# A change to a kernel

A Trainium2 kernel in raw Bass. Each change is traced through the code before it is run; then its result is given, and at the end why.

## The inputs

From the reference program:

~~~python
D_MODEL = 1024
BATCH = 1
SEQ = 256
DEPTH = 2
CHUNK = 64
HEAD_DIM = 64
D_POOL = D_MODEL // 4
POOL_WINDOWS = (2, 4, 8, 16)
N_POOL_GROUPS = len(POOL_WINDOWS)
POOL_GROUP = D_POOL // N_POOL_GROUPS
D_CHUNK = 3 * D_MODEL // 8
N_CHUNK_HEADS = D_CHUNK // HEAD_DIM
LEFT_CHUNKS = 8
BAND = (LEFT_CHUNKS + 1) * CHUNK
REL_CLIP = 128
D_SB = D_MODEL - D_POOL - D_CHUNK
N_SB_HEADS = D_SB // HEAD_DIM
SB_BLOCK = 128
D_IN = D_POOL + 3 * D_CHUNK + 3 * D_SB
D_FF = ((8 * D_MODEL // 3 + 127) // 128) * 128
N_EXPERTS = 8
TOP_K = 2
D_FF_EXPERT = D_FF
N_DENSE = (DEPTH + 1) // 2
N_MOE = DEPTH // 2
ALPHA = (2.0 * DEPTH) ** 0.25
BETA = (8.0 * DEPTH) ** -0.25
LN_EPS = 1e-5
RMS_EPS = 1e-6
NEG_INF = -1e30
GRID_W = 64
BLOCK = 128
NA_HEADS = 8
NA_ROW_K = 8
NA_COL_K = 16
SW_Q_HEADS = 8
SW_KV_HEADS = 2
SW_WINDOW = 128
DIFF_HEADS = 4
N_BRANCH = 3
BRANCH_W = 512
D_FF_2 = 2816
ROPE_THETA = 10000.0
EPS = 1e-6
NEG = -1e30
A_W = NA_HEADS * HEAD_DIM
B_QW = SW_Q_HEADS * HEAD_DIM
def setup_inputs(seed=0):
    out = dict(first_inputs(seed))
    for name, value in second_inputs(seed + 1).items():
        if name != "x":
            out[name + "_2"] = value
    return out
def setup_inputs(seed=0):
    import zlib
    import numpy as np
    out = dict(_drawn_inputs(seed))
    spreads = {}
    factors = {'pool_scale': 3.155, 'sw_sink_2': 8.0, 'diff_lambda_k1_2': 4.998, 'ffn2_post_g_2': 2.706}
    for name, (base, spread) in spreads.items():
        noise = np.random.default_rng([zlib.crc32(name.encode()), seed]).standard_normal(out[name].shape)
        drawn = base * np.exp(spread * noise) if base else spread * noise
        out[name] = __import__('jax').numpy.asarray(drawn.astype(out[name].dtype))
    for name, factor in factors.items():
        out[name] = (out[name] * factor).astype(out[name].dtype)
    return out
~~~

## The kernel

This version passes the check below. Parts that the changes do not touch are left out, as marked.

~~~python
import math
from contextlib import ExitStack
import numpy as np
import concourse.bass as bass
from concourse import mybir
F32 = mybir.dt.float32
F32R = mybir.dt.float32r
I32 = mybir.dt.int32
U32 = mybir.dt.uint32
BF16 = mybir.dt.bfloat16
ALU = mybir.AluOpType
ACT = mybir.ActivationFunctionType
AX_X = mybir.AxisListType.X
P = 128
D = 1024
S = 256
TT = S // P
KD = D // P
HD = 64
N_LAYERS = 2
FF = 2816
FCH = 256
N_FCH = FF // FCH
N_EXPERTS = 8
# ... lines 25 to 32 left out
D_IN = 2560
# ... lines 34 to 38 left out
RMS_EPS = 1e-6
# ... lines 40 to 97 left out
    earlier = np.broadcast_to(np.tril(np.ones((8, 8)), -1).reshape(1, 64), (P, 64))
    return {"c_slots": slots.astype(np.float32), "c_tokens": np.ascontiguousarray(tokens, dtype=np.float32), "c_masks": masks, "c_causal": causal, "c_rope": rope, "c_pool": pool.astype(np.float32),
            "c_ident": np.eye(P, dtype=np.float32), "c_earlier": np.ascontiguousarray(earlier, dtype=np.float32)}
class Chunk:
    def __init__(self, half, rest):
        self.half, self.rest = half, rest
    def at(self, base):
        return self.half * 2 + (self.rest + base)
    def turns(self, first):
        return self.half + (self.rest // 2 + first)
    def next(self, n=1):
        return Chunk(self.half, self.rest + n)
# ... lines 110 to 115 left out
def program(nc, a, out):
    with ExitStack() as ctx:
        def sb(name, shape, dt=F32):
            return ctx.enter_context(nc.sbuf_tensor(name, shape, dt))
        def sem(name):
            return ctx.enter_context(nc.semaphore(name))
# ... lines 122 to 130 left out
        rows = sb("rows", [P, TT, D_IN])
        raw_a = sb("raw_a", [P, 2, 4096])
        hi_a = sb("hi_a", [P, 2, 4096], F32R)
        lo_a = sb("lo_a", [P, 2, 4096], F32R)
        with nc.sbuf_tensor("mixb", [P, TT, 3072], F32) as mixb:
            pass
        with nc.sbuf_tensor("lo_b", [P, 2, 2048], F32R) as lo_b:
            pass
# ... lines 139 to 146 stand in the diff
        vec = sb("vec", [P, 2, D])
        qkT = sb("qkT", [P, 2, 512])
        with nc.sbuf_tensor("raw_c", [P, 2048], F32) as raw_c:
            pass
        sc = sb("sc", [P, 2, TT, S])
        pT = sb("pT", [P, 2, TT, S])
        bias = sb("bias", [P, 2, TT, S])
        mask = sb("mask", [P, TT, S])
        ident = sb("ident", [P, P])
        rope = sb("rope", [P, 2, TT, HD])
        pre_g = sb("pre_g", [P, 3 * N_LAYERS * KD])
        stat = sb("stat", [P, 256])
        earlier = sb("earlier", [P, 64])
# ... lines 160 to 166 left out
        ss = stat[:, 0:8]
# ... lines 168 to 172 left out
        pre_rstd = stat[:, 152:154]
# ... lines 174 to 177 left out
        esink = stat[:, 48:56].rearrange("p (s t) -> p s t", t=TT)
        rsum = stat[:, 56:64].rearrange("p (s t) -> p s t", t=TT)
        logit = stat[:, 64:80].rearrange("p (t e) -> p t e", t=TT)
        top = stat[:, 80:82]
        rank = stat[:, 208:224].rearrange("p (t e) -> p t e", t=TT)
        gates = stat[:, 104:120].rearrange("p (t e) -> p t e", t=TT)
        gsum = stat[:, 120:122]
# ... lines 185 to 190 stand in the diff
        slot_of = stat[:, 176:192].rearrange("p (t e) -> p t e", t=TT)
        most = stat[:, 192:193]
# ... lines 193 to 195 left out
        before_op = bias[:, 0, 0, P:2 * P]
        any_op = bias[:, 0, 1, 0:P]
# ... lines 198 to 203 stand in the diff
        def places(which):
            return tp[:, which // 2, 8 * which:8 * which + 8]
        def pick(odd):
            return (hT_hi, hT_lo)[odd][:, 2, :]
        def put(odd):
            return (hT_hi, hT_lo)[odd][:, 3, :]
        acc = ctx.enter_context(nc.psum_tensor("acc", [P, 4, 512], F32))
        pp = ctx.enter_context(nc.psum_tensor("pp", [P, TT, 512], F32))
        tp = ctx.enter_context(nc.psum_tensor("tp", [P, 2, 512], F32))
# ... lines 213 to 236 left out
        s_blo = sem("s_blo")
        s_bused = sem("s_bused")
# ... lines 239 to 244 stand in the diff
        s_gained = sem("s_gained")
        s_thi = sem("s_thi")
        s_tlo = sem("s_tlo")
# ... lines 248 to 254 left out
        s_pre = sem("s_pre")
# ... lines 256 to 333 left out
        block = ctx.enter_context(nc.Block())
# ... lines 335 to 505 left out
        def _(pe):
# ... lines 507 to 536 left out
                    turn_tile(0, src, n["rows"] + 1, n["g"], n["lo"])
# ... lines 538 to 557 left out
            def products(out_ap, ks, ts, wh, wl):
                ks = list(ks)
                if n["fresh"]:
# ... lines 561 to 571 left out
                    ks = ks[4:]
# ... lines 573 to 588 left out
            def wait_pp():
                if n["ppa"]:
                    pe.wait_ge(s_ppa, n["ppa"])
                if n["ppv"]:
                    pe.wait_ge(s_ppv, n["ppv"])
            def turn_ahead(g, lo):
                turn_tile(0, x, n["rows"] + 1, g, lo)
                n["ahead"] = 1
            def project_out(width, chunks):
                pe.wait_ge(s_accfree, n["acc"]) if n["acc"] else None
                for j in range(chunks):
                    slot = take_a()
                    wh = hi_a[:, slot, 0:KD * width].rearrange("p (k n) -> p k n", k=KD)
                    wl = lo_a[:, slot, 0:KD * width].rearrange("p (k n) -> p k n", k=KD)
                    for tt in range(TT):
                        wait_tile(tt)
                        for h in range(width // 512):
                            cs = slice(h * 512, (h + 1) * 512)
                            ks, ts = list(range(KD)), slice(tt * P, (tt + 1) * P)
                            if tt == 1 and j + 1 == chunks:
# ... lines 609 to 611 left out
                                ks = ks[6:]
# ... lines 613 to 629 left out
            def gather(e, count):
                turn_pick(e, count)
                one_hot, bank = pick(e.odd), 2 * e.odd
                for k in range(KD):
                    ks = slice(k * P, (k + 1) * P)
# ... lines 635 to 643 left out
            def scatter(tt, bank, odd, halves=(0, 1)):
                lhs = put(odd)[:, tt * P:(tt + 1) * P]
                for h in halves:
                    cs = slice(512 * h, 512 * (h + 1))
                    for part, src in enumerate((y_hi, y_lo)):
# ... lines 649 to 657 stand in the diff
                    wl = lo_a[:, slot, :].rearrange("p (g k n) -> p g k n", g=2, k=KD)
                    pe.wait_ge(s_ahi, a0 + 1)
                    wait_pp()
                    for h in range(2):
                        pe.wait_ge((s_ghifront, s_ghi)[h], 1)
                        for k in range(4 * h, 4 * h + 4):
                            nc.tensor.matmul(pp[:, 0, :], uT_hi[:, k, 0:P], wh[:, :, k, :], start=(k == 0), stop=False,
                                             skip_group_check=True)
                    for h in range(2):
                        pe.wait_ge((s_glofront, s_glo)[h], 1)
                        for k in range(4 * h, 4 * h + 4):
                            nc.tensor.matmul(pp[:, 0, :], uT_lo[:, k, 0:P], wh[:, :, k, :], start=False, stop=False,
                                             skip_group_check=True)
# ... lines 671 to 674 left out
                    mm.then_inc(s_pp, TT)
                def gate_up(c, e, j):
                    if sparse and isinstance(j, int) and j == 0 and is_first(e):
# ... lines 678 to 680 left out
                    pe.wait_ge(s_alo, c.at(a0 + 1))
                    opening = experts == 1 and isinstance(j, int) and j == 1
                    if c.rest == 0:
# ... lines 684 to 696 stand in the diff
                                      lambda k: wh[:, :, k, :], lambda k: wl[:, :, k, :])
                        mm.then_inc(s_pp, TT // tiles)
                def turn(c):
                    bank = (g0 + c.rest) % 2
                    pe.wait_ge(s_ppv, c.half * 4 + (2 * c.rest + 2 + ppv0))
                    pe.wait_ge(s_tlo, c.at(lo0 - 1))
# ... lines 703 to 709 stand in the diff
                    pe.wait_ge(s_blo, c.at(b0 + 1))
                    pe.wait_ge(s_tlo, c.at(lo0 + 1))
                def part(c, kk, tt, e, j, halves=(0, 1)):
                    slot = (b0 - 1 + c.rest) % 2
                    first = isinstance(j, int) and j == 0 and kk == 0 and (sparse or is_first(e))
                    last = isinstance(j, int) and j == N_FCH - 1 and kk == 1 and (sparse or experts == 1 or is_last(e))
                    bank = 2 * e.odd if sparse else 2 * tt
                    hb = hi_c if slot and not sparse or is_last_rows(e, j) and sparse else hi_b
                    k, ts = (slot, slice(kk * P, (kk + 1) * P)) if sparse else (2 * slot + kk,
                                                                                slice(tt * P, (tt + 1) * P))
                    for h in halves:
                        cs = slice(kk * 1024 + h * 512, kk * 1024 + (h + 1) * 512)
                        mm = split3(acc[:, bank + h, :], hT_hi[:, k, ts], hT_lo[:, k, ts], hb[:, cs],
                                    lo_b[:, slot, cs], first, last)
                    return mm
# ... lines 725 to 730 left out
                def head():
                    gate_up(Chunk(0, 0), Expert(0, 0), 0)
                    if experts > 1:
                        turn(Chunk(0, 0))
                def side_b(c, e, j):
                    if not sparse and isinstance(j, int) and j == 0 and is_first(e):
# ... lines 737 to 746 stand in the diff
                        part(c, 0, 0, e, j)
                        turn(c.next())
# ... lines 749 to 754 stand in the diff
                    if j == 1 and not is_last(e):
                        turn_pick(Expert(None, 1 - e.odd), e.index + 2)
# ... lines 757 to 765 left out
                def tail(c, e, j):
# ... lines 767 to 782 left out
                    for tt in range(TT):
                        if experts == 1 and tt == 1:
                            part(Chunk(c.half, c.rest - 1), 1, 1, e, j - 1).then_inc(s_bused, 1)
                        for h in range(2):
# ... lines 787 to 806 stand in the diff
                maps = MAPS[kind]
                items = maps // 2 if kind == "diff" else maps
                per = maps // items
                vw = 128 if kind == "diff" else HD
                m0, i0, tq0 = n["map"], n["item"], n["qkT"]
# ... lines 812 to 821 left out
                def qk(m):
                    M = m0 + m
# ... lines 824 to 914 left out
            slot = [0]
# ... lines 916 to 921 stand in the diff
                    for _ in range(count):
# ... lines 923 to 929 left out
                        if what == "out":
                            bank, ks, cs = half, range(4), slice(512 * half, 512 * half + 512)
                            pe.wait_ge(s_tlo, turned[tt])
                        else:
                            bank, ks, cs = tt, range(4 * half, 4 * half + 4), slice(0, width)
                            wait_tile(tt)
                        if (what == "out" or half == 0) and fill_free[bank] is not None:
                            pe.wait_ge(*fill_free[bank])
                        depth = 4 if what == "out" else KD
                        wh = hi_a[:, slot[0], 0:depth * width].rearrange("p (k n) -> p k n", k=depth)
                        wl = lo_a[:, slot[0], 0:depth * width].rearrange("p (k n) -> p k n", k=depth)
# ... lines 941 to 960 left out
                def turn(src, c0, tt):
                    n["lo"] += 1
                    group([(kk * P, src[:, tt, c0 + kk * P:c0 + (kk + 1) * P]) for kk in range(4)],
                          (s_tlo, n["lo"]), 0)
                    n["g"] += 1
                    turned[tt] = n["lo"]
# ... lines 967 to 1104 left out
                def turn(tt, k0, bank):
                    n["rows"] += 1
                    n["lo"] += 1
                    n["g"] += 1
                    turned[tt, k0] = n["lo"]
                    pe.wait_ge(s_rows, n["rows"])
                    src = [t[:, tt, (k0 + kk) * P:(k0 + kk + 1) * P] for kk in range(4)]
                    if bank is not None:
                        group([(kk * P, src[kk]) for kk in range(4)], (s_tlo, n["lo"]), bank)
                        return
                    pe.wait_ge(*fill_free[0])
                    for kk in range(4):
                        mm = nc.tensor.transpose(pp[:, 0, kk * P:(kk + 1) * P], src[kk], ident[:, :])
                    mm.then_inc(s_tps, 1)
                    fill_free[0] = (s_tlo, n["lo"])
# ... lines 1120 to 1254 left out
            for i in range(N_LAYERS):
                transpose_rows(x, at=6, idle=0 if i else 8)
                first_mixer(i)
                transpose_rows(x, at=KD if i else 6, idle=16 if i else 4)
# ... lines 1259 to 1261 left out
                else:
                    ffn(1)
            for l in range(N_LAYERS):
# ... lines 1265 to 1275 stand in the diff
            landed = [-16, -16]
            n["b"], n["bu"] = 1, 2
            landed_b = [0, 0]
            def hi_chunk_a(freed=None):
# ... lines 1280 to 1284 left out
                nc.scalar.activation(hi_a[:, slot, :], raw_a[:, slot, :], ACT.Copy).then_inc(s_ahi, 1)
                n["a"] += 1
            def hi_tile(tt, gained=False):
                for g in range(2):
# ... lines 1289 to 1293 left out
                    else:
                        act.wait_ge(s_tps, n["g"])
                        src = tp[:, (n["g"] - 1) % 2, :]
                    nc.scalar.activation(uT_hi[:, 4 * g:4 * g + 4, tt * P:(tt + 1) * P],
                                         src.rearrange("p (k s) -> p k s", k=4), ACT.Copy).then_inc(s_thi, 1)
            def hi_turned(tt):
                n["g"] += 1
                act.wait_ge(s_tps, n["g"])
                nc.scalar.activation(hT_hi[:, :, tt * P:(tt + 1) * P], tp[:, 0, :].rearrange("p (k s) -> p k s", k=4),
                                     ACT.Copy).then_inc(s_thi, 1)
# ... lines 1304 to 1329 left out
            def gathered_opening():
# ... lines 1331 to 1335 left out
                nc.scalar.activation(put(0), pp[:, 1, 0:S], ACT.Copy)
            def split_y(odd):
                nc.scalar.activation(y_hi[:, :].rearrange("p (h c) -> p h c", h=2), acc[:, 2 * odd:2 * odd + 2, :],
                                     ACT.Copy).then_inc(s_yhi, 1)
            def split_y_half(odd, h):
                nc.scalar.activation(y_hi[:, 512 * h:512 * h + 512], acc[:, 2 * odd + h, :], ACT.Copy) \
                  .then_inc(s_yhi, 1)
# ... lines 1343 to 1348 stand in the diff
                    if final and isinstance(c.half, int) and c.at(0) >= last - 1:
                        return
                    slot = (a1 + c.rest) % 2
                    if part == 0:
                        act.wait_ge(s_al[slot], c.turns(0) * 32 + (base[slot] + 32))
# ... lines 1354 to 1371 stand in the diff
                        act.wait_ge(s_bl[slot], c.turns(0) * 16 + (base_b[slot] + 16))
                    else:
                        act.wait_ge(s_blast, 16)
                    nc.scalar.activation(dst[:, :], raw_b[:, slot, :] if src is None else src, ACT.Copy) \
                      .then_inc(s_bhi, 1)
                def last_rows(c):
                    act.wait_ge(s_bused, c.at(bu0 - 1))
                    hi_rows(c, hi_c if (b0 - 1 + c.rest) % 2 else hi_b)
                def down_side(c, src=None):
                    slot = (b0 - 1 + c.rest) % 2
                    hi_hidden(c)
                    act.wait_ge(s_bused, c.at(bu0 if sparse else bu0 - 1))
                    hi_rows(c, hi_c if slot and not sparse else hi_b, src)
                def head():
                    if sparse:
                        nc.scalar.activation(stat[:, 146:147], zcol, ACT.Silu)
                    if scaled:
                        n["pre"] += 1
                        act.wait_ge(s_pre, n["pre"])
                    body(Chunk(0, 0), Expert(0, 0), None)
                def body(c, e, j):
# ... lines 1393 to 1405 left out
                    if experts == 1 and isinstance(j, int) and j == N_FCH - 1:
# ... lines 1407 to 1409 left out
                        hi_hidden(c)
# ... lines 1411 to 1416 stand in the diff
                    if sparse and isinstance(j, int) and j == 0:
                        act.wait_ge(s_bused, c.at(bu0))
                        split_y(1 - e.odd)
                    if sparse and isinstance(j, int) and j == 4 and not is_last(e):
# ... lines 1421 to 1432 left out
                        landed_b[(b0 - 1 + c) % 2] += 16
# ... lines 1434 to 1441 stand in the diff
                    for d in src.shape[1:]:
# ... lines 1443 to 1449 left out
                    if n["ss"]:
                        act.wait_ge(s_ss, n["ss"])
# ... lines 1452 to 1454 left out
            def soft_exp(m, kind):
                M = n["m0"] + m
# ... lines 1457 to 1471 left out
            def sb_sigmoids(m):
                M = n["m0"] + m
# ... lines 1474 to 1477 left out
            def attend(kind, between, behind, item, turned=None):
# ... lines 1479 to 1482 left out
                def pair():
                    n["g"] += 1
                    act.wait_ge(s_tps, n["g"])
                    nc.scalar.activation(qkT[:, n["qkT"] % 2, :], tp[:, 0, :], ACT.Copy).then_inc(s_qkT, 1)
# ... lines 1487 to 1774 left out
        def _(dve):
            n = Tally()
            def link(ins):
                n["dve"] += 1
                ins.then_inc(s_dve, 1)
                dve.wait_ge(s_dve, n["dve"])
# ... lines 1781 to 1797 left out
            def lo_tile(tt, gained=False):
                for g in range(2):
# ... lines 1800 to 1803 left out
                    ks, ts = slice(4 * g, 4 * g + 4), slice(tt * P, (tt + 1) * P)
# ... lines 1805 to 1814 left out
            def lo_halves(size=4096, parts=(0, 1)):
# ... lines 1816 to 1819 left out
                for part in parts:
                    dve.wait_ge(*((s_ahalf, n["half"]), (s_ahi, n["a"]))[part])
                    cs = slice(part * size // 2, (part + 1) * size // 2)
                    ins = nc.vector.tensor_tensor(lo_a[:, slot, cs], raw_a[:, slot, cs],
                                                  hi_a[:, slot, cs].bitcast(F32), ALU.subtract)
                    if part:
                        ins.then_inc(s_alo, 1)
# ... lines 1827 to 1834 left out
            def wait_pre():
                n["pre"] += 1
                dve.wait_ge(s_pre, n["pre"])
            def write_pick(e, count):
                for tt in range(TT):
                    ins = nc.vector.tensor_scalar(pick(e.odd)[:, tt * P:(tt + 1) * P], slot_ids,
                                                  slot_of[:, tt, bass.ds(count, 1)], None, ALU.is_equal)
                ins.then_inc(s_pick, 1)
# ... lines 1843 to 1862 left out
            def split_y(odd, count):
                dve.wait_ge(s_yhi, count)
                nc.vector.tensor_tensor(y_lo[:, :].rearrange("p (h c) -> p h c", h=2), acc[:, 2 * odd:2 * odd + 2, :],
                                        y_hi[:, :].rearrange("p (h c) -> p h c", h=2).bitcast(F32),
                                        ALU.subtract).then_inc(s_ylo, 1)
            def split_y_half(odd, count, h):
                dve.wait_ge(s_yhi, count)
                cs = slice(512 * h, 512 * h + 512)
                nc.vector.tensor_tensor(y_lo[:, cs], acc[:, 2 * odd + h, :], y_hi[:, cs].bitcast(F32), ALU.subtract) \
                  .then_inc(s_ylo, 1)
            def merge(tt, bank, e):
                dve.wait_ge(s_merged, e * 2 + 1)
                o = merged[:, tt, :].rearrange("p (h c) -> p h c", h=2)
                nc.vector.scalar_tensor_tensor(out=o, in0=acc[:, bank:bank + 2, :],
                                               scalar=gates[:, tt, bass.ds(e, 1)], in1=o, op0=ALU.mult,
# ... lines 1878 to 1886 stand in the diff
                def lo_next(c, part):
                    if final and isinstance(c.half, int) and c.at(0) >= N_FCH - 2:
                        return
                    slot = (a1 + c.rest) % 2
                    dve.wait_ge((s_ahalf, s_ahi)[part], c.at((half0, a1)[part] + 1))
                    cs = slice(part * 2048, (part + 1) * 2048)
                    ins = nc.vector.tensor_tensor(lo_a[:, slot, cs], raw_a[:, slot, cs],
# ... lines 1894 to 1907 stand in the diff
                                                                 scalar=gates[:, tt, bass.ds(e.index, 1)],
                                                                 in1=u, op0=ALU.mult, op1=ALU.mult)
                        ins.then_inc(s_ppv, TT // tiles)
# ... lines 1911 to 1919 stand in the diff
                    dve.wait_ge(s_bhi, c.at(b0 + 1))
# ... lines 1921 to 1923 left out
                    if own:
                        dve.wait_ge(s_bused, c.at(bu0 - 1))
                        src = raw_c[:, :]
                    nc.vector.tensor_tensor(lo_b[:, slot, :], src, hb[:, :].bitcast(F32),
                                            ALU.subtract).then_inc(s_blo, 1)
# ... lines 1929 to 1981 left out
                n["a"] += k
# ... lines 1983 to 1989 stand in the diff
                return rest
            def norm_sum(tt, sparse=False, factor=ALPHA):
                bank = 2 - 2 * tt if sparse else 2 * tt
                for h in range(2):
                    dve.wait_ge((s_accfront, s_acc)[h][tt], n["acc"])
                    o, y = x[:, tt, 512 * h:512 * h + 512], acc[:, bank + h, :]
                    total = (sm, smb)[h][:, tt:tt + 1]
                    if sparse:
                        ins = nc.vector.scalar_tensor_tensor(out=o, in0=y, scalar=gates[:, tt, N_EXPERTS - 1:N_EXPERTS],
                                                             in1=o, op0=ALU.mult, op1=ALU.add, accum_out=total)
                    else:
                        ins = nc.vector.scalar_tensor_tensor(out=o, in0=o, scalar=factor, in1=y, op0=ALU.mult,
                                                             op1=ALU.add, accum_out=total)
                link(ins)
                nc.vector.tensor_scalar(nmean[:, tt:tt + 1], sm[:, tt:tt + 1], smb[:, tt:tt + 1], -1.0 / D * D ** -0.5,
                                        ALU.add, ALU.mult).then_inc(s_nmean, 1)
# ... lines 2006 to 2044 left out
            def post_front(tt, slot):
                for h in range(2):
# ... lines 2047 to 2049 left out
                    ins = nc.vector.tensor_tensor(merged[:, tt, cs], acc[:, 2 * tt + h, :], vec[:, slot, cs], ALU.mult)
# ... lines 2051 to 2074 left out
            def attend(kind, dst, ahead, item, done=None, opening=None, early=None):
# ... lines 2076 to 2080 left out
                def scores(m):
                    M = m0 + m
# ... lines 2083 to 2121 left out
                def stick(m):
                    M = m0 + m
# ... lines 2124 to 2134 left out
                def combine(it):
                    M = m0 + 2 * it
# ... lines 2137 to 2151 left out
                def output(it):
                    I, M = i0 + it, m0 + it
# ... lines 2154 to 2405 left out
                def turn(which):
                    dve.wait_ge(s_fea, evicted[which][0])
                    dve.wait_ge(s_fev, evicted[which][1])
                    rotate(projected(which)[1], 2 if which == "kb" else 8, which == "qb")
# ... lines 2410 to 2619 left out
        def _(g):
            n = Tally()
            def link(ins):
                n["pool"] += 1
                ins.then_inc(s_pool, 1)
                g.wait_ge(s_pool, n["pool"])
# ... lines 2626 to 2634 left out
            def root(count, c0, c1, eps, signalled):
                n["ss"] += count
                if count:
                    g.wait_ge(s_ss, n["ss"])
                dst = pre_rstd if signalled is s_pre else rstd[:, c0:c1]
                link(nc.gpsimd.tensor_scalar(ss[:, c0:c1], ss[:, c0:c1], eps, None, ALU.add))
                nc.gpsimd.tensor_tensor(dst, ss[:, c0:c1], half_pow[:, c0:c1], ALU.pow).then_inc(signalled, 1)
# ... lines 2642 to 2674 left out
            def layer_norm():
                for tt in range(TT):
# ... lines 2677 to 2693 stand in the diff
                    g.dma_start(x_rows[tt * P:(tt + 1) * P, :], x[:, tt, :]).then_inc(s_xstored, 16)
                g.wait_ge(s_xstored, 16 * TT)
                for e in range(1, N_EXPERTS):
# ... lines 2697 to 2699 left out
                    g.indirect_dma_start(out=picked[:, :], out_offset=None, in_=x_rows,
                                         in_offset=bass.IndirectOffsetOnAxis(ap=token_at[:, 0:1], axis=0),
                                         bounds_check=S - 1, oob_is_err=False).then_inc(s_picked, 16)
# ... lines 2703 to 2709 left out
            def rotate(c0):
                for tt in range(TT):
                    v = mixb[:, tt, c0:c0 + 512].rearrange("p (h d) -> p h d", d=HD)
                    w = t[:, tt, 0:512].rearrange("p (h d) -> p h d", d=HD)
                    for half in range(2):
                        o = slice(32 * half, 32 * half + 32)
                        i_ = slice(32 - 32 * half, 64 - 32 * half)
                        ins = nc.gpsimd.tensor_tensor(w[:, :, o], v[:, :, i_],
# ... lines 2718 to 2734 left out
            for i in range(N_LAYERS):
# ... lines 2736 to 2754 left out
                    nc.gpsimd.memset(merged[:, :, :], 0.0).then_inc(s_merged, 1)
                layer_norm()
# ... lines 2757 to 2763 stand in the diff
                g.dma_start(sink[:, :], row_bcast(a["sw_sink_2"][l])).then_inc(s_lam, 16)
                load_mask(2)
# ... lines 2766 to 2779 left out
                store_bias(NA_HEADS - 1)
                for slot in range(2):
# ... lines 2782 to 2788 stand in the diff
                     .then_inc(s_biasl[slot], 16)
# ... lines 2790 to 2804 left out
                root(0, 0, 6, RMS_EPS / (1.0 - lam_init) ** 2, s_rstd)
                n["sum"] += 1
                g.wait_ge(s_sum, n["sum"])
                root(0, 6, 8, RMS_EPS / (1.0 - lam_init) ** 2, s_rstd)
# ... lines 2809 to 2818 stand in the diff
def by_chunk(w, widths):
    *lead, rows, _ = w.shape
    v = np.moveaxis(w.reshape(*lead, rows // P, P, -1), -3, -2)
    parts = np.split(v, np.cumsum(widths)[:-1], axis=-1)
    return np.ascontiguousarray(np.concatenate([p.reshape(*lead, P, -1) for p in parts], axis=-1))
def gate_and_up(gate, up):
# ... lines 2825 to 2834 left out
def laid_out(inputs):
    w = {k: np.asarray(v) for k, v in inputs.items()}
    out = {name: np.ascontiguousarray(w[name]) for name in NAMES}
    pre = np.stack([w["ffn1_pre_g_2"], w["mix_pre_g_2"], w["ffn2_pre_g_2"]], axis=1)
# ... lines 2839 to 2871 left out
~~~

## The check

Each version is built for the chip and then run in the instruction-level simulator with its race detector on. The run must end, and the outputs must be finite and agree with the reference within bounds. A version can fail by a data race, a semaphore race, a deadlock, NaN or inf, wrong values, a read of memory that it has not written, or a refusal by the build. The simulator fills memory that was never written with NaN and refuses most reads of bytes that still belong to an earlier tile.

## Change 1, to the kernel above

~~~diff
--- before.py
+++ after.py
@@ -139,8 +139,8 @@
         raw_b = sb("raw_b", [P, 2, 2048])
         hi_b = sb("hi_b", [P, 2048], F32R)
         x = sb("x", [P, TT, D])
-        uT_hi = sb("uT_hi", [P, KD, S], F32R)
-        uT_lo = sb("uT_lo", [P, KD, S], F32R)
+        uT = sb("uT", [P, 2, KD, S], F32R)
+        uT_hi, uT_lo = uT[:, 0, :, :], uT[:, 1, :, :]
         hT_hi = sb("hT_hi", [P, 4, S], F32R)
         hT_lo = sb("hT_lo", [P, 4, S], F32R)
         merged = sb("merged", [P, TT, D])
@@ -185,6 +185,7 @@
         lam_s = stat[:, 124:126]
         lam_e = stat[:, 126:128]
         nlam = stat[:, 128:129]
+        post_eps = stat[:, 224:226]
         nsink = stat[:, 136:144]
         zcol = stat[:, 144:145]
         chosen = stat[:, 160:176].rearrange("p (t e) -> p t e", t=TT)
@@ -198,6 +199,9 @@
         token_ids = bias[:, 1, 0, :]
         token_sum = stat[:, 194:195]
         hi_c = x_hi[:, :, :].rearrange("p t d -> p (t d)")
+        by_token = qkT[:, 0, 0:S]
+        def block_bank(block, g):
+            return (pp[:, 1 - g, :] if block else tp[:, g, :])
         def centred(tt):
             return rows[:, 0, 512 + D * tt:512 + D * (tt + 1)]
         sums = rows[0:64, :, 0:512]
@@ -239,6 +243,12 @@
         s_pp = sem("s_pp")
         s_ppa = sem("s_ppa")
         s_ppv = sem("s_ppv")
+        s_gate = sem("s_gate")
+        s_low = sem("s_low")
+        s_gsum = sem("s_gsum")
+        s_graw = sem("s_graw")
+        s_upsum = sem("s_upsum")
+        s_bytoken = sem("s_bytoken")
         s_acc = [sem("s_acc0"), sem("s_acc1")]
         s_accfree = sem("s_accfree")
         s_tps = sem("s_tps")
@@ -649,9 +659,39 @@
                         mm = nc.tensor.matmul(acc[:, bank + h, :], lhs, src[:, cs], start=(part == 0),
                                               stop=(part == 1), skip_group_check=True)
                 return mm
-            def ffn(experts, sparse=False, ahead=False):
+            def ffn(experts, sparse=False, ahead=False, scaled=False):
                 a0, b0, g0, lo0, ppv0 = n["a"], n["b"], n["g"], n["lo"], n["ppv"]
                 tiles = 1 if sparse else TT
+                dense = experts == 1
+                turns = 1 + scaled if dense else experts * N_FCH
+                if scaled:
+                    n["pre"] += 1
+                    n["bytoken"] += 1
+                def turn_factors():
+                    pe.wait_ge(s_pre, n["pre"])
+                    for tt in range(TT):
+                        mm = nc.tensor.transpose(pp[:, 0, tt * P:(tt + 1) * P],
+                                                 pre_rstd[:, tt:tt + 1].to_broadcast([P, P]), ident[:, :])
+                    mm.then_inc(s_tps, 1)
+                def gate_up_blocks(slot, opening):
+                    wh = hi_a[:, slot, :].rearrange("p (g k n) -> p g k n", g=2, k=KD)
+                    wl = lo_a[:, slot, :].rearrange("p (g k n) -> p g k n", g=2, k=KD)
+                    for block in range(2):
+                        if opening and block == 1:
+                            if scaled:
+                                pe.wait_ge(s_bytoken, n["bytoken"])
+                            turn(Chunk(0, 0))
+                        ws = slice(block * P, (block + 1) * P)
+                        for g in range(2):
+                            if opening and block and g:
+                                pe.wait_ge(s_tlo, lo0 + 1)
+                            bank = block_bank(block, g)
+                            for k in range(KD):
+                                nc.tensor.matmul(bank.rearrange("p (c s) -> p c s", c=2), wh[:, g, k, ws], uT[:, :, k, :],
+                                                 start=(k == 0), stop=False, skip_group_check=True)
+                                mm = nc.tensor.matmul(bank[:, 0:S], wl[:, g, k, ws], uT_hi[:, k, :], start=False,
+                                                      stop=(k == KD - 1), skip_group_check=True)
+                            mm.then_inc((s_gate, s_pp)[g], 1)
                 def gate_up_gathered():
                     slot = a0 % 2
                     wh = hi_a[:, slot, :].rearrange("p (g k n) -> p g k n", g=2, k=KD)
@@ -684,13 +724,16 @@
                         wait_pp()
                     else:
                         pe.wait_ge(s_ppv, c.half * 4 + (2 * c.rest - opening + ppv0))
+                    if dense and not (isinstance(j, int) and j == 0):
+                        if opening and scaled:
+                            turn_factors()
+                        gate_up_blocks(slot, opening)
+                        return
                     if sparse and isinstance(j, int) and j == 0:
                         pe.wait_ge(s_glo, e.index + 1)
                     wh = hi_a[:, slot, :].rearrange("p (g k n) -> p g k n", g=2, k=KD)
                     wl = lo_a[:, slot, :].rearrange("p (g k n) -> p g k n", g=2, k=KD)
                     for tt in range(tiles):
-                        if opening and tt == 1:
-                            turn(Chunk(c.half, c.rest - 1))
                         wait_tile(tt)
                         tile = e.odd if sparse else tt
                         mm = products(pp[:, tt, :], range(KD), slice(tile * P, (tile + 1) * P),
@@ -703,7 +746,7 @@
                     for kk in range(2):
                         for tt in range(tiles):
                             at = (kk * tiles + tt) * P
-                            mm = nc.tensor.transpose(tp[:, bank, at:at + P],
+                            mm = nc.tensor.transpose((pp[:, 0, :] if dense else tp[:, bank, :])[:, at:at + P],
                                                      rows[:, tt, FCH + kk * P:FCH + (kk + 1) * P], ident[:, :])
                     mm.then_inc(s_tps, 1)
                 def enter(c):
@@ -737,10 +780,8 @@
                         pe.wait_ge(s_accfree, n["acc"])
                     if experts == 1 and isinstance(j, int) and j == N_FCH - 2:
                         enter(c)
-                        part(c, 0, 0, e, j)
-                        turn(c.next())
-                        part(c, 0, 1, e, j)
-                        part(c, 1, 0, e, j)
+                        for kk, tt in ((0, 0), (0, 1), (1, 0)):
+                            part(c, kk, tt, e, j)
                         return
                     if sparse and is_last(e) and isinstance(j, int) and j == N_FCH - 2:
                         enter(c)
@@ -749,6 +790,8 @@
                         part(c, 1, 0, e, j).then_inc(s_bused, 1)
                         return
                     down(c, e, j).then_inc(s_bused, 1)
+                    if dense:
+                        return
                     turn(c.next())
                     if not sparse or not isinstance(j, int):
                         return
@@ -787,20 +830,20 @@
                             part(c, 0, tt, e, j, (h,))
                             if ahead and tt == 1 and h == 1:
                                 bank_free[0] = bank_free[1] = (s_tlo, lo0 + experts * N_FCH)
-                                turn_ahead(g0 + experts * N_FCH, lo0 + experts * N_FCH)
+                                turn_ahead(g0 + turns, lo0 + experts * N_FCH)
                             part(c, 1, tt, e, j, (h,)).then_inc((s_accfront, s_acc)[h][tt], 1)
                 ffn_walk(pe, experts, gate_up, side_b, head, tail)
                 k = experts * N_FCH
                 n["a"] += k
                 n["b"] += k
-                n["g"] += k
+                n["g"] += turns
                 n["lo"] += k
                 n["pp"] += 2 * k
                 n["ppa"] += 2 * k
                 n["ppv"] += 2 * k
                 if not ahead:
                     bank_free[0] = bank_free[1] = (s_tlo, n["lo"])
-                pp_free[:] = [(s_ppv, n["ppv"] - 1), (s_ppv, n["ppv"])]
+                pp_free[:] = [(s_ppv, n["ppv"] - (not dense)), (s_ppv, n["ppv"])]
                 n["acc"] += 1
             def attend(kind, src, between, behind, item):
                 q0, k0, v0 = MIX_AT[kind]
@@ -916,6 +959,7 @@
             fill_free = [None, None]
             def mixer():
                 n["unit"] = 0
+                n["pre"] += 1
                 fill_free[:] = pp_free
                 turned, evicted = {}, {}
                 def units(count):
@@ -1265,11 +1309,11 @@
                 if l == 0:
                     spin(40, pp[:, 1, 0:P])
                 transpose_rows(x, at=7 if l else 6, idle=0 if l else 8)
-                ffn(1, ahead=True)
+                ffn(1, ahead=True, scaled=True)
                 transpose_rows(x, at=7)
                 mixer()
                 transpose_rows(x, at=7)
-                ffn(1, ahead=l + 1 < N_LAYERS)
+                ffn(1, ahead=l + 1 < N_LAYERS, scaled=True)
         @block.scalar
         def _(act):
             n = Tally()
@@ -1343,6 +1387,8 @@
             def ffn(experts, final=False, sparse=False, scaled=False):
                 a1, b0, g0, pp0, bu0 = n["a"], n["b"], n["g"], n["pp"], n["bu"]
                 tiles = 1 if sparse else TT
+                dense, gate0 = experts == 1, n["gate"]
+                turns = 1 + scaled if dense else experts * N_FCH
                 last = experts * N_FCH - 1
                 base, base_b = list(landed), list(landed_b)
                 def hi_next(c, part):
@@ -1354,18 +1400,42 @@
                     cs = slice(part * 2048, (part + 1) * 2048)
                     nc.scalar.activation(hi_a[:, slot, cs], raw_a[:, slot, cs], ACT.Copy) \
                       .then_inc((s_ahalf, s_ahi)[part], 1)
+                def is_opening(c):
+                    return isinstance(c.half, int) and c.at(0) == 0
+                def low_part(c, block, g):
+                    if g:
+                        act.wait_ge(s_pp, c.half * 4 + (2 * c.rest + block + 1 + pp0))
+                    else:
+                        act.wait_ge(s_gate, c.half * 4 + (2 * c.rest + block - 1 + gate0))
+                    nc.scalar.activation(rows[:, block, (2 + g) * FCH:(3 + g) * FCH], block_bank(block, g)[:, S:2 * S],
+                                         ACT.Copy).then_inc(s_low, 1)
                 def silu(c, which=range(tiles)):
                     for tt in which:
+                        if dense and not is_opening(c):
+                            low_part(c, tt, 0)
+                            act.wait_ge(s_gsum, c.half * 4 + (2 * c.rest + tt - 1 + gate0))
+                            nc.scalar.activation(rows[:, tt, 0:FCH], rows[:, tt, 0:FCH], ACT.Silu).then_inc(s_ppa, 1)
+                            low_part(c, tt, 1)
+                            continue
                         act.wait_ge(s_pp, c.half * 4 + (2 * c.rest + tt + 1 + TT - tiles + pp0))
                         nc.scalar.activation(rows[:, tt, 0:FCH], pp[:, tt, 0:FCH], ACT.Silu,
                                              scale=pre_rstd[:, tt:tt + 1] if scaled else 1.0) \
                           .then_inc(s_ppa, TT // tiles)
                 def hi_hidden(c):
                     slot = (b0 - 1 + c.rest) % 2
-                    act.wait_ge(s_tps, c.at(g0 + 1))
+                    if dense and not is_opening(c):
+                        act.wait_ge(s_ppv, c.half * 4 + (2 * c.rest + 2 + pp0))
+                        nc.scalar.activation(hT_hi[:, 2 * slot:2 * slot + 2, :], rows[:, :, FCH:2 * FCH], ACT.Copy) \
+                          .then_inc(s_thi, 1)
+                        return
+                    act.wait_ge(s_tps, c.at(g0 + turns if dense else g0 + 1))
                     ks = slice(slot, slot + 1) if sparse else slice(2 * slot, 2 * slot + 2)
                     nc.scalar.activation(hT_hi[:, ks, :].rearrange("p k s -> p (k s)"),
-                                         tp[:, (g0 + c.rest) % 2, 0:tiles * S], ACT.Copy).then_inc(s_thi, 1)
+                                         (pp[:, 0, :] if dense else tp[:, (g0 + c.rest) % 2, :])[:, 0:tiles * S],
+                                         ACT.Copy).then_inc(s_thi, 1)
+                def factors():
+                    act.wait_ge(s_tps, g0 + 1)
+                    nc.scalar.activation(by_token, pp[:, 0, 0:S], ACT.Copy).then_inc(s_bytoken, 1)
                 def hi_rows(c, dst, src=None):
                     slot = (b0 - 1 + c.rest) % 2
                     if src is None:
@@ -1411,6 +1481,8 @@
                         hi_next(c, 0)
                     else:
                         silu(c)
+                        if scaled and is_opening(c):
+                            factors()
                         hi_next(c, 0)
                         down_side(c, raw_c[:, :] if is_last_rows(e, j) else None)
                     hi_next(c, 1)
@@ -1434,8 +1506,10 @@
                 n["bu"] += k - 1
                 n["a"] += k
                 n["b"] += k
-                n["g"] += k
+                n["g"] += turns
                 n["pp"] += 2 * k
+                if dense:
+                    n["gate"] += 2 * (k - 1)
             def squares(srcs, unused=None):
                 for src, col, b, scale in srcs:
                     w = 1
@@ -1878,9 +1952,16 @@
                                                op1=ALU.add).then_inc(s_merged, 1)
             def ffn(experts, final=False, sparse=False, scaled=False):
                 a1, b0, g0, hi0, ppa0, half0 = n["a"], n["b"], n["g"], n["thi"], n["ppa"], n["half"]
+                low0, graw0 = n["low"], n["graw"]
                 bu0 = n["bu"] + 2
                 tiles = 1 if sparse else TT
+                dense = experts == 1
+                turns = 1 + scaled if dense else experts * N_FCH
                 left = []
+                if scaled:
+                    n["bytoken"] += 1
+                def is_opening(c):
+                    return isinstance(c.half, int) and c.at(0) == 0
                 def rest():
                     for c, part in left:
                         lo_next(c, part)
@@ -1894,14 +1975,30 @@
                                                   hi_a[:, slot, cs].bitcast(F32), ALU.subtract)
                     if part:
                         ins.then_inc(s_alo, 1)
+                def block_sums(c, block):
+                    gate, low_gate, low_up = (rows[:, block, k * FCH:(k + 1) * FCH] for k in (0, 2, 3))
+                    dve.wait_ge(s_low, c.half * 8 + (4 * c.rest + 2 * block - 3 + low0))
+                    ins = nc.vector.tensor_tensor(gate, block_bank(block, 0)[:, 0:S], low_gate, ALU.add)
+                    if scaled:
+                        ins.then_inc(s_graw, 1)
+                        if isinstance(c.half, int) and c.at(0) == 1 and block == 0:
+                            dve.wait_ge(s_bytoken, n["bytoken"])
+                        dve.wait_ge(s_graw, c.half * 4 + (2 * c.rest + block - 1 + graw0))
+                        ins = nc.vector.tensor_tensor(gate, gate, by_token, ALU.mult)
+                    ins.then_inc(s_gsum, 1)
+                    dve.wait_ge(s_low, c.half * 8 + (4 * c.rest + 2 * block - 2 + low0))
+                    nc.vector.tensor_tensor(low_up, block_bank(block, 1)[:, 0:S], low_up, ALU.add).then_inc(s_upsum, 1)
+                    dve.wait_ge(s_upsum, c.half * 4 + (2 * c.rest + block - 1 + low0 // 2))
+                    dve.wait_ge(s_ppa, c.half * 4 + (2 * c.rest + block + 1 + ppa0))
+                    nc.vector.tensor_tensor(rows[:, block, FCH:2 * FCH], gate, low_up, ALU.mult).then_inc(s_ppv, 1)
                 def hidden(c, e, which=range(tiles)):
                     for tt in which:
+                        if dense and not is_opening(c):
+                            block_sums(c, tt)
+                            continue
                         dve.wait_ge(s_ppa, c.half * 4 + (2 * c.rest + tt + 1 + TT - tiles + ppa0))
                         o, s, u = rows[:, tt, FCH:2 * FCH], rows[:, tt, 0:FCH], pp[:, tt, FCH:2 * FCH]
-                        if scaled:
-                            ins = nc.vector.scalar_tensor_tensor(out=o, in0=s, scalar=pre_rstd[:, tt:tt + 1], in1=u,
-                                                                 op0=ALU.mult, op1=ALU.mult)
-                        elif experts == 1 or sparse:
+                        if experts == 1 or sparse:
                             ins = nc.vector.tensor_tensor(o, s, u, ALU.mult)
                         else:
                             ins = nc.vector.scalar_tensor_tensor(out=o, in0=s,
@@ -1911,9 +2008,14 @@
                 def turned(c):
                     slot = (b0 + c.rest) % 2
                     dve.wait_ge(s_thi, c.at(hi0 + 1))
+                    if dense and not is_opening(c):
+                        ks = slice(2 * slot, 2 * slot + 2)
+                        nc.vector.tensor_tensor(hT_lo[:, ks, :], rows[:, :, FCH:2 * FCH], hT_hi[:, ks, :].bitcast(F32),
+                                                ALU.subtract).then_inc(s_tlo, 1)
+                        return
                     ks = slice(slot, slot + 1) if sparse else slice(2 * slot, 2 * slot + 2)
                     nc.vector.tensor_tensor(hT_lo[:, ks, :].rearrange("p k s -> p (k s)"),
-                                            tp[:, (g0 + c.rest) % 2, 0:tiles * S],
+                                            (pp[:, 0, :] if dense else tp[:, (g0 + c.rest) % 2, :])[:, 0:tiles * S],
                                             hT_hi[:, ks, :].rearrange("p k s -> p (k s)").bitcast(F32),
                                             ALU.subtract).then_inc(s_tlo, 1)
                 def lo_b_rows(c, spare=False, own=False):
@@ -1983,7 +2085,11 @@
                 n["half"] += k
                 n["b"] += k
                 n["bu"] += k - 1
-                n["g"] += k
+                n["g"] += turns
+                if dense:
+                    n["low"] += 4 * (k - 1)
+                if scaled:
+                    n["graw"] += 2 * (k - 1)
                 n["thi"] += k
                 n["pp"] += 2 * k
                 n["ppa"] += 2 * k
@@ -2677,17 +2783,20 @@
                     root(1, 6 + tt, 7 + tt, LN_EPS, s_rstd)
                 load_gain()
                 load_gain()
-            def post_norm(factor):
+            def post_norm(factor, unscaled=False):
                 for tt in range(TT):
                     n["ss"] += 2
                     g.wait_ge(s_ss, n["ss"])
                     link(nc.gpsimd.tensor_scalar(ss[:, tt:tt + 1], ss[:, tt:tt + 1], ssb[:, tt:tt + 1],
-                                                 RMS_EPS / factor ** 2, ALU.add, ALU.add))
+                                                 post_eps[:, tt:tt + 1] if unscaled else RMS_EPS / factor ** 2,
+                                                 ALU.add, ALU.add))
                     nc.gpsimd.tensor_tensor(rstd[:, tt:tt + 1], ss[:, tt:tt + 1], half_pow[:, tt:tt + 1], ALU.pow) \
                       .then_inc(s_rstd, 1)
                 load_gain()
-            def pre_norm():
+            def pre_norm(factor=None):
                 root(2, 2, 4, RMS_EPS, s_pre)
+                if factor:
+                    link(nc.gpsimd.tensor_scalar(post_eps, ss[:, 2:4], RMS_EPS / factor ** 2, None, ALU.mult))
             def rows_of_experts():
                 for tt in range(TT):
                     g.wait_ge(s_xhi, tt + 1)
@@ -2757,7 +2866,7 @@
                 if i == 1:
                     rows_of_experts()
                 layer_norm()
-            pre_norm()
+            pre_norm(0.5)
             for l in range(N_LAYERS):
                 for k, name in enumerate(("q1", "k1", "q2", "k2")):
                     g.dma_start(lam4[:, k, :], row_bcast(a["diff_lambda_%s_2" % name][l])).then_inc(s_lam, 16)
@@ -2782,7 +2891,7 @@
                     n["nb_st%d" % slot] += 16
                     g.wait_ge(s_nbst[slot], n["nb_st%d" % slot])
                 load_mask(3)
-                post_norm(0.5)
+                post_norm(0.5, True)
                 pre_norm()
                 def load_na(h, slot):
                     g.dma_start(bias[:, slot, :, :], na_bias[h].rearrange("(t p) k -> p t k", p=P)) \
@@ -2809,10 +2918,10 @@
                 load_gain()
                 load_gain()
                 post_norm(0.5)
-                pre_norm()
-                post_norm(0.5)
+                pre_norm(0.5)
+                post_norm(0.5, True)
                 if l + 1 < N_LAYERS:
-                    pre_norm()
+                    pre_norm(0.5)
 NAMES = ["x", "pool_w", "pool_scale", "g_mix", "ln1_g", "ln1_b", "ln2_g", "ln2_b", "moe_router",
          "ffn1_post_g_2", "sw_sink_2", "diff_lambda_q1_2", "diff_lambda_k1_2",
          "diff_lambda_q2_2", "diff_lambda_k2_2", "diff_subln_g_2", "b_gate_2", "mix_post_g_2", "ffn2_post_g_2"]
~~~

### Trace

1. Hunks in order.
- `uT_hi`/`uT_lo` become views of one `uT [P,2,KD,S]`.
- `post_eps = stat[:,224:226]`, `by_token = qkT[:,0,0:S]` and `block_bank` are new.
- New semaphores: `s_gate, s_low, s_gsum, s_graw, s_upsum, s_bytoken`.
- PE: `turn_factors` and `gate_up_blocks` (banks tp0, tp1, pp1, pp0). The opening hidden is turned into pp0 and later turns are dropped. `n["g"]` grows by `turns`, `pp_free` changes, and `mixer` counts `pre`.
- ACT: `low_part`, `silu`, `hi_hidden`, `factors`, and the counts `g` and `gate`.
- DVE: `block_sums`, `hidden`, `turned`, and the counts `g`, `low`, `graw`.
- Pool: `post_norm(…, unscaled)` and `pre_norm(factor)`.

2. Shapes. `uT` takes 2·8·256·4 = 16384 bytes, the same as the two old tensors. The moving operand `uT[:, :, k, :]` is [P,2,256], 512 columns, into one 2 KiB bank viewed `(c s)`. Columns 0:256 get wh·hi + wl·hi and columns 256:512 get wh·lo. The start flag sits on the 512-wide matmul at k=0. It clears the whole bank, as the Trainium skill's page on PSUM says, and both halves are then written. `stop` stays off for the upper half; the same page says last_mm has no effect, and `skip_group_check=True` is passed.

3. Layout. `ws` picks FF columns block·128, so the output has FF on partitions and tokens on the free axis. `rows[:, block, FCH:2*FCH]` copied to `hT_hi[:, 2*slot+block, :]` matches `k = 2*slot + kk` in `part`. For chunk 0, `at = (kk*tiles+tt)*P` gives k=kk and token tt·128 in pp0, 512 columns in all.

4. Is a factor lost? `hidden` no longer multiplies by `pre_rstd` on the up side, in chunk 0 or later. The gate is scaled in both: `scale=pre_rstd` in chunk 0, `by_token` afterwards. Hence y' = y/r for every chunk. The post norm then needs eps/r². `root` leaves `ss[:,2:4]` = ms+eps = 1/r², and `post_eps` is that times RMS_EPS/0.25. `post_norm(0.5, True)` adds it after both ffns; the mixer keeps the plain form. The algebra holds.

5. `by_token`: transposing `pre_rstd[:,tt].to_broadcast([P,P])` gives r[token] along the free axis on every partition, for 256 tokens. PE `pre` counts: ffn 1, mixer 2, ffn 3, matching the `pre_norm` calls.

6. Opening, scaled. `gate_up(1)` waits `s_ppv >= ppv0+1`, so tile 0 of pp0 has been read, and `turn_factors` writes pp0[0:256], raising `s_tps` to g0+1. Block 0 fills tp0 and tp1. Those held the x transposes, and chunk 0's products already consumed `uT_lo`, so their readers are done. Block 1 waits `s_bytoken`, meaning ACT has read pp0. `turn` waits ppv0+2 and writes pp0, and `s_tps` = g0+2 = g0+turns, which is what `hi_hidden` asks. The gate goes to pp1, free at ppv0+2. The up part goes to pp0 after `s_tlo >= lo0+1`, when DVE has read it. Unscaled: turns=1, g0+1.

7. Does `factors` deadlock? ACT now holds back `hi_next(c,0)` until PE reaches `gate_up(1)`. `hi_next` returns for c ≥ 9 when final, so call c serves chunk c+2; chunks 0 and 1 are split beforehand. PE needs only `s_alo` for chunk 1, ppv0+1 and `s_pre`, none of which comes from `hi_next(0)`. The printed lines show no cycle, though the DVE body order is left out.

8. Counts relative to the bases.
- Chunk 1: `s_gate` waits 1, 2; `s_pp` 3, 4; `s_low` 1, 2 then 3, 4; `s_graw` and `s_gsum` 1, 2; `s_upsum` 1, 2.
- Chunk 5 block 1: `s_gate` 10, `s_pp` 12, `s_low` 19 and 20.
- Chunk 10 block 1: gate 20, pp 22, low 40, ppv 22.
- Totals `gate += 20`, `low += 40`, `graw += 20` match, and `low0 // 2` advances by 20 as `s_upsum` does.

9. PSUM sharing. ACT reads [S:2S] of a bank, increments `s_low`, and only then DVE reads [0:S]. PE refills for chunk c≥2 after `s_ppv >= 2c+ppv0`. That follows both banks' reads, since the last multiply waits `s_upsum` and `s_ppa`. Each DVE instruction has at most one PSUM input. No bank conflict appears.

10. SBUF reuse. `low_gate` of c+1 is written after ACT waited `s_gsum` of c. `low_up` of c+1 is written after `hi_hidden(c)` waited `s_ppv`. The gate read-after-write on DVE is closed by `s_graw`. Hidden rows of c are overwritten by DVE after `turned(c)`, whose `s_thi` wait covers ACT's read, given that the body order is hidden then turned. The in-place Silu follows `s_gsum`.

11. Removed turns. Formerly `s_tps` from `turn(c)` also told ACT that `down(c-2)` had left the hT slot. Now `hi_hidden(c)` waits `s_ppv` of c, which implies that `gate_up(c)` finished. PE issues that after `down(c-2)`, and matmuls complete in program order per the skill's TensorE page. That closes it.

12. The base used there: `act.wait_ge(s_ppv, … + pp0)` takes ACT's `n["pp"]`, while PE uses `n["ppv"]`. Both grow 22 per dense ffn and equally per sparse chunk. Whether a mixer or router step moves them unequally is in lines left out. A mismatch would hang or race; nothing printed shows one.

13. Hand-over. `turn_ahead(g0+turns, …)` waits for `s_tlo` of the last chunk through `bank_free`, after the tp banks are read. `pp_free` now asks the full ppv for bank 0, which is right because pp0 holds block 1's up part. `qkT[:,0]` is next written by ACT, after its last `s_ppv` wait has followed DVE's last `by_token` read.

14. `post_eps` follows the signalled pow but is linked before `post_norm`. Whether columns 224:226 are free cannot be seen in full: `rank` ends at 224 and no printed view lies above it. Scratch in rows 512:1024 overlaps `centred(0)`, a norm-stage view; its users are not printed.

15. Weighing. The riskiest new access is the reuse of pp0 for factors, turned hidden and up sums within chunk 1. It is closed by `pe.wait_ge(s_bytoken, …)` and `pe.wait_ge(s_tlo, lo0 + 1)`. The remaining doubts are the `pp0` base and the unseen column use. The forecast is a pass.

Verdict before the run: it passes the check (chance of passing: 70 in 100).

### Result

The version passed the check. It also gave the right result on a Trainium2 chip.

## Why change 1 passed

A near version failed with a data race:

~~~text
PsumBankConflict: PSUM bank conflict (core 0): PE WRITE(pp) and the earlier Activation READ(pp) both use PSUM bank 4, partitions 0-31, and nothing orders them: the earlier instruction is Activation instruction #762 and engine PE is only synchronized with Activation instructions through #761.
Prior Instruction I-15462 : ACT Activation wait:S[s_tps]>=130 out=[dt.float32@qkT_set:[[1024, 128], [1, 256]]] in=[dt.float32@pp_set:[[1024, 128], [1, 256]], 0, 1, 0] func=ActivationFunctionType.Copy  update:S[s_bytoken]++1
[cut]
~~~

From that version to this one:

~~~diff
--- before.py
+++ after.py
@@ -667,4 +667,5 @@
                 if scaled:
                     n["pre"] += 1
+                    n["bytoken"] += 1
                 def turn_factors():
                     pe.wait_ge(s_pre, n["pre"])
@@ -678,4 +679,6 @@
                     for block in range(2):
                         if opening and block == 1:
+                            if scaled:
+                                pe.wait_ge(s_bytoken, n["bytoken"])
                             turn(Chunk(0, 0))
                         ws = slice(block * P, (block + 1) * P)
~~~

The easiest place to break is pp bank 0 in the opening chunk. `turn_factors` fills it, ACT's `factors` copies it to `by_token`, and `turn(Chunk(0, 0))` then overwrites it with the hidden transposes. The line that keeps this right is `pe.wait_ge(s_bytoken, n["bytoken"])`, placed before that turn. Its value comes from `n["bytoken"] += 1`, once per scaled ffn.

The near version lacks both lines. Its turn waits only for `s_ppv` at ppv0+2 and an older `s_tlo`. DVE's `s_ppv` follows ACT's Silu of tile 1, likely instruction #761, but not the next ACT instruction. The message names that one, #762: a Copy of 256 columns of pp into qkT that updates `s_bytoken`. "PE is only synchronized with Activation instructions through #761" fits this exactly. The writing PE instruction is not printed; it is likely the first transpose of `turn`.

The rule comes from the message and from the Trainium skill's PSUM page: two engines on one bank and quadrant must be ordered. Later in the chunk, `pe.wait_ge(s_tlo, lo0 + 1)` guards the up product's reuse of the same bank.

The trace in hindsight. Step 6 decided it: it names the `s_bytoken` wait as the proof that ACT has read pp0, the very line the near version lacked. The recounted values of step 8 hold: chunk 5 block 1 gives 10, 12, 19 and 20; chunk 10 block 1 gives 20, 22, 40 and 22. Steps 7, 10, 12 and 14 leaned on left-out lines. The pass settles, for the check and for the chip run's result, the doubts about a cycle through `factors`, the `pp0` base in the `s_ppv` wait, and the use of stat columns 224:226 and of rows 512:1024.

To carry over. When a change gives one PSUM bank an extra tenant between existing ones, check that the next writer waits for that tenant's own reader, since a semaphore chained through an earlier instruction of the same engine does not cover it.
